# A change to a kernel

A Trainium2 kernel in raw Bass. Each change is traced through the code before it is run; then its result is given, and at the end why.

## The inputs

From the reference program:

~~~python
D_MODEL = 1024
BATCH = 1
SEQ = 128
DEPTH = 1
DEC_BATCH = 1
DEC_SEQ = 1024
PAST_LEN = 128
GRID_W = 64
EPS = 1e-6
NEG_INF = -1e30
N_BRANCH = 3
MIX_W = D_MODEL // 2
M_HEADS = 4
M_DH = MIX_W // M_HEADS
M_CHUNK = 128
C_GROUPS = 4
C_DG = MIX_W // C_GROUPS
C_CHUNK = 128
A_HEADS = 8
A_KV = 2
A_GROUP = A_HEADS // A_KV
A_DH = MIX_W // A_HEADS
A_KVW = A_KV * A_DH
WINDOW = 128
A_BLOCK = 128
ROPE_BASE = 10000.0
ROPE_AXIS = A_DH // 2
ROPE_FREQS = ROPE_AXIS // 2
N_KEYS = 128
N_EXPERTS = N_KEYS * N_KEYS
PEER_HEADS = 8
PEER_DK = 256
PEER_TOPK = 16
PEER_BLOCK = 128
IN_W = 7 * MIX_W + 4 * M_HEADS + 2 * A_KVW
kernel_name = 'hybrid_mlstm_gmlp_swa_peer_diffusion_step'
~~~

The reference program's inputs, by name, type and shape:

~~~text
x_prompt: float32 [1, 128, 1024]
x_sample: float32 [1, 1024, 1024]
cache_k: float32 [1, 1, 128, 2, 64]
cache_v: float32 [1, 1, 128, 2, 64]
state_C: float32 [1, 1, 2, 4, 128, 128]
state_n: float32 [1, 1, 2, 4, 128]
state_m: float32 [1, 1, 2, 4]
c: float32 [1, 1024]
c_ctx: float32 [1024]
w_ada: float32 [1, 1024, 6144]
b_ada: float32 [1, 6144]
g_norm1: float32 [1, 1024]
g_norm2: float32 [1, 1024]
w_in: float32 [1, 1024, 3856]
b_gates_m: float32 [1, 4, 4]
g_mlstm: float32 [1, 4, 128]
w_spatial: float32 [1, 4, 128, 128]
b_spatial: float32 [1, 4, 128]
sink: float32 [1, 8]
w_branch: float32 [1, 3, 512, 1024]
w_merge: float32 [1, 1024, 3072]
b_merge: float32 [1, 3072]
w_out: float32 [1, 1024, 1024]
w_peer_q: float32 [1, 1024, 2048]
peer_keys: float32 [1, 8, 2, 128, 128]
peer_u: float32 [1, 16384, 1024]
peer_v: float32 [1, 16384, 1024]
g_final: float32 [1024]
~~~

## The kernel

This version passes the check below. Parts that the changes do not touch are left out, as marked.

~~~python
from contextlib import ExitStack
import numpy as np
import concourse.bass as bass
from concourse import mybir
F32 = mybir.dt.float32
U32 = mybir.dt.uint32
# ... lines 7 to 12 stand in the diff
LAT = 8
TILES = 1 + LAT
EPS = 1e-6
MIX = D // 2
MH, MD = 4, 128
AH, AKV, AD = 8, 2, 64
IN_W = 7 * MIX + 4 * MH + 2 * AKV * AD
NEXP = 16384
PH, TOPK = 8, 16
PICKS = PH * TOPK
HP = 2 * PH
# ... lines 24 to 28 left out
        self.eng, self.sem, self.base, self.n, self.i, self.per = eng, sem, 0, 0, None, 0
# ... lines 30 to 37 left out
    def link(self, ins):
        ins.then_inc(self.sem, 1)
        self.n += 1
        self.eng.wait_ge(self.sem, self.value())
# ... lines 42 to 45 left out
def group_rows(h):
    kv = h // (AH // AKV)
    return slice(kv * AD, (kv + 1) * AD)
# ... lines 49 to 93 left out
def modulate(nc, T, keep):
    NB = MOD_FIRST
    with nc.cleanup_on_exit(), ExitStack() as ctx:
        sb = lambda n, s, d=F32: ctx.enter_context(nc.sbuf_tensor(n, s, d))
        sem = nc.alloc_semaphore
# ... lines 99 to 109 left out
        def _(sp):
            sp.dma_start(cond[:, 0, :], T["c_ctx"].rearrange("(k p) -> p k", p=P), allow_slow_non_contiguous=True).then_inc(cond_in, 16)
            sp.dma_start(cond[:, 1, :], T["c"][0].rearrange("(k p) -> p k", p=P), allow_slow_non_contiguous=True).then_inc(cond_in, 16)
            sp.dma_start(mod[:], T["b_ada"][:, 0:MOD_FIRST * 512].to_broadcast([2, MOD_FIRST * 512])).then_inc(bias_in, 16)
# ... lines 114 to 144 left out
        def _(dve):
            dve.wait_ge(bias_in, 16)
            with dve.Fori(0, NB // 2) as i:
                for u in range(2):
                    dve.wait_ge(prod, 2 * i + u + 1)
                    at = (2 * i + u) * 512
                    nc.vector.tensor_tensor(cols(mod, at, 512), ps[u][0:2, :], cols(mod, at, 512),
                                            ALU.add).then_inc(mod_done, 1)
def load_norm_rows(sp, T, scale_t, shift_t, gain_t, row, sc_col, sh_col, gain, done):
    sp.dma_start(scale_t, T["mod"][row:row + 1, sc_col * D:(sc_col + 1) * D].to_broadcast([P, D])).then_inc(done, 16)
    sp.dma_start(shift_t, T["mod"][row:row + 1, sh_col * D:(sh_col + 1) * D].to_broadcast([P, D])).then_inc(done, 16)
    sp.dma_start(gain_t, gain.to_broadcast([P, D])).then_inc(done, 16)
def project(nc, T, keep):
    with nc.cleanup_on_exit(), ExitStack() as ctx:
        sb = lambda n, s, d=F32: ctx.enter_context(nc.sbuf_tensor(n, s, d))
        sem = nc.alloc_semaphore
# ... lines 161 to 200 left out
        step = sem("pj_dve_step")
# ... lines 202 to 208 left out
        rank = [sum(c[2] == b[2] for c in ZB[:j + 1]) for j, b in enumerate(ZB)]
# ... lines 210 to 217 left out
        def _(sp):
# ... lines 219 to 222 left out
            sp.dma_start(gb[:], T["b_gates_m"].rearrange("a g h -> a (g h)").to_broadcast([P, 16])).then_inc(small_in, 16)
# ... lines 224 to 248 left out
        def _(pool):
# ... lines 250 to 259 left out
            for tile_, col in ((scale1, 1), (shift1, 0)):
                pool.dma_start(tile_[:], T["mod"][1:2, col * D:(col + 1) * D].to_broadcast([P, D])).then_inc(rows2_in, 16)
# ... lines 262 to 387 left out
        def _(dve):
# ... lines 389 to 394 left out
            def norm(t):
                dve.wait_ge(ss_done, t + 1)
                nc.vector.tensor_scalar(ss[:, 1:2], ss[:, 0:1], 1.0 / D, EPS, ALU.mult, ALU.add).then_inc(ms_done, 1)
                dve.wait_ge(rstd_done, t + 1)
                s.link(nc.vector.scalar_tensor_tensor(out=h[:], in0=x[:], scalar=ss[:, 2:3], in1=scale1[:], op0=ALU.mult, op1=ALU.mult))
                nc.vector.tensor_tensor(h[:], h[:], shift1[:], ALU.add).then_inc(h_done, 1)
            def tile(t, final=False):
# ... lines 402 to 410 left out
                heads = qka[:, 0:640].rearrange("p (h d) -> p h d", h=10)
                if is_first(t):
                    nc.vector.tensor_copy(paired(qr[:, 0:8, :]), heads[:, 0:8, :].rearrange("p (b a) d -> p b a d", b=2))
                    nc.vector.tensor_copy(qr[:, 8:10, :], heads[:, 8:10, :]).then_inc(qr_done, 1)
                else:
# ... lines 416 to 427 left out
                    nc.vector.tensor_tensor(qr[:, 8:10, :], rot_c[:, 8:10, :], turned_s[:, 8:10, :], ALU.add).then_inc(qr_done, 1)
                dve.wait_ge(ssv_done, t + 1)
                nc.vector.tensor_scalar(ss[:, 4:5], ss[:, 3:4], 1.0 / MIX, EPS, ALU.mult, ALU.add).then_inc(msv_done, 1)
# ... lines 431 to 457 left out
def mlstm(nc, T, keep):
    W = MD + 1
# ... lines 460 to 462 left out
    with nc.cleanup_on_exit(), ExitStack() as ctx:
        sb = lambda n, s, d=F32: ctx.enter_context(nc.sbuf_tensor(n, s, d))
        sem = nc.alloc_semaphore
# ... lines 466 to 523 left out
        step = sem("ml_dve_step")
        block = ctx.enter_context(nc.Block())
        def order(eng, cell, between=None, steps=None):
# ... lines 527 to 542 left out
        def _(sp):
# ... lines 544 to 574 left out
            for q in range(NM):
                sp.dma_start(mod_rows[q], T["b_ada"][:, (MOD_FIRST + q) * 512:(MOD_FIRST + q + 1) * 512].to_broadcast([2, 512])).then_inc(mod_bias_in, 16)
# ... lines 577 to 596 left out
        def _(pool):
# ... lines 598 to 604 left out
            for q in range(NM):
                pool.wait_ge(mod_read, q + 1)
                nc.gpsimd.tensor_tensor(mod_rows[q], mod_raw[:, q % 2, :], mod_rows[q], ALU.add).then_inc(mod_done, 1)
# ... lines 608 to 743 left out
        def _(dve):
# ... lines 745 to 748 left out
            nc.vector.tensor_tensor(log_f[:], log_f[:], tmp[:], ALU.subtract).then_inc(f_done, 1)
# ... lines 750 to 765 left out
            nc.vector.tensor_tensor(g[:], li[:], b[:], ALU.subtract).then_inc(g_done, 1)
# ... lines 767 to 803 left out
            def exponent(s, d, t):
# ... lines 805 to 807 left out
                nc.vector.scalar_tensor_tensor(out=arg[:].rearrange("p (h n) -> p h n", h=MH), in0=ps[0][:].rearrange("p (h n) -> p h n", h=MH),
                                               scalar=-1.0, in1=causal[:, d, :].unsqueeze(1).to_broadcast([P, MH, P]),
                                               op0=ALU.mult, op1=ALU.add).then_inc(arg_done, 1)
            def cell(s, n, d, t, following):
# ... lines 812 to 821 left out
                nc.vector.tensor_tensor(vw[:], v1[d][:], wt[:, :, e:e + 1].to_broadcast([P, MH, W]), ALU.mult).then_inc(vw_done, 1)
# ... lines 823 to 859 left out
def attend(nc, T, keep):
    with nc.cleanup_on_exit(), ExitStack() as ctx:
        sb = lambda n, s, d=F32: ctx.enter_context(nc.sbuf_tensor(n, s, d))
        sem = nc.alloc_semaphore
# ... lines 864 to 892 left out
        step, gain_done = sem("at_dve_step"), sem("at_gain_done")
# ... lines 894 to 902 left out
        def _(sp):
# ... lines 904 to 908 left out
            sp.dma_start(sink, T["sink"].to_broadcast([P, AH])).then_inc(small_in, 16)
# ... lines 910 to 912 left out
            sp.dma_start(gm[:], T["g_mlstm"].rearrange("a h n -> a (h n)").to_broadcast([P, MIX])).then_inc(gm_in, 16)
# ... lines 914 to 920 left out
            for s, unit in enumerate(weight_units()[0:W]):
# ... lines 922 to 928 left out
            for n, c in enumerate((2, 4, 3)):
# ... lines 930 to 952 left out
        def _(pe):
# ... lines 954 to 1000 left out
            for u in range(NH + 1):
# ... lines 1002 to 1007 left out
                for q, (at, kind, n) in enumerate(turns):
# ... lines 1009 to 1011 left out
        def _(act):
# ... lines 1013 to 1028 left out
            for u in range(NH + 1):
# ... lines 1030 to 1038 left out
                for q, (at, kind, n) in enumerate(turns):
# ... lines 1040 to 1045 left out
            for q, (at, kind, n) in enumerate(turns):
# ... lines 1047 to 1049 left out
        def _(dve):
            s_ = Steps(dve, step)
            dve.wait_ge(small_in, 48)
            dve.wait_ge(win_in[0], 16)
            def softmax(u):
# ... lines 1055 to 1060 left out
                s_.link(nc.vector.tensor_tensor(sm[u % 2][:, 0:w], ps_s[u % 3][:, 0:w], mask(u), ALU.add))
                s_.link(nc.vector.tensor_reduce(top[:, at:at + 1], sm[u % 2][:, 0:w], AX_X, ALU.max))
# ... lines 1063 to 1065 left out
            def squares(m):
                s_.link(nc.vector.tensor_tensor(hs[:], hd[:, 0, m * MIX:(m + 1) * MIX], hd[:, 1, m * MIX:(m + 1) * MIX], ALU.add))
                s_.link(nc.vector.tensor_tensor(sq[:], hs[:], hs[:], ALU.mult))
                s_.link(nc.vector.tensor_reduce(ms[:], sq[:].rearrange("p (h n) -> p h n", h=MH), AX_X, ALU.add))
                nc.vector.tensor_scalar(ms[:], ms[:], 1.0 / MD, EPS, ALU.mult, ALU.add).then_inc(ms_done, 1)
            def mixed(m):
                dve.wait_ge(rstd_done, m + 1)
                s_.link(nc.vector.tensor_tensor(hs[:].rearrange("p (h n) -> p h n", h=MH), hs[:].rearrange("p (h n) -> p h n", h=MH),
                                                rstd[:].unsqueeze(2).to_broadcast([P, MH, MD]), ALU.mult))
# ... lines 1075 to 1078 left out
            def differ(t):
                part = slice(t % 2 * AH, t % 2 * AH + AH)
                nc.vector.tensor_tensor(es[:, part], sink, top[:, part], ALU.subtract).then_inc(diff_done, 1)
            def mixed_a(t):
                part = slice(t % 2 * AH, t % 2 * AH + AH)
                dve.wait_ge(es_done, t + 1)
                s_.link(nc.vector.tensor_tensor(rec[:, part], es[:, part], total[:, part], ALU.add))
# ... lines 1086 to 1089 left out
                nc.vector.tensor_tensor(ya.rearrange("p (h n) -> p h n", h=AH), ps_o[:].rearrange("p (h n) -> p h n", h=AH),
                                        rec[:, part].unsqueeze(2).to_broadcast([P, AH, AD]), ALU.mult).then_inc(ya_done, 1)
            for u in range(NH):
# ... lines 1093 to 1097 left out
                    squares(GT * t + h // 2)
                if h in (2, 4, 6):
                    mixed(GT * t + h // 2 - 1)
                if h == AH - 1:
# ... lines 1102 to 1108 stand in the diff
        self.hold = sb(f"{name}_hold", [P, 2])
        self.v16 = sb(f"{name}_v16", [P, 2, TOPK])
        self.i16 = sb(f"{name}_i16", [P, 2, TOPK], U32)
        self.i16f = sb(f"{name}_i16f", [P, 2, TOPK])
        self.cand = sb(f"{name}_cand", [P, TOPK, TOPK])
        self.vs = sb(f"{name}_vs", [P, TOPK])
        self.ic = sb(f"{name}_ic", [P, TOPK], U32)
# ... lines 1116 to 1122 stand in the diff
        for r, v in zip(rows, values):
            last = nc.vector.max(v[:, 0:8], r)
        link(last)
        carry()
# ... lines 1127 to 1141 left out
    def counted(self, dve, step, number, done):
        count = [number * PICK + done]
        def link(ins):
            ins.then_inc(step, 1)
# ... lines 1146 to 1183 stand in the diff
    s_.link(nc.vector.reciprocal(tot[:], tot[:]))
    s_.link(nc.vector.tensor_tensor(gw, heads, tot[:].unsqueeze(2).to_broadcast([P, PH, TOPK]), ALU.mult))
GROUPS = ((0, 1, 2), (3, 4, 5), (6, 7, 8))
NG, GT = len(GROUPS), len(GROUPS[0])
GN = GT * P
NM, NO, NQ = 3 * DC, DC, HP
W = 5
# ... lines 1191 to 1196 left out
def load_unit(sp, T, keep, s, unit):
    kind, g, j = unit
    slot, into = keep.w_or_v[:, (s % W) * 1536:(s % W + 1) * 1536], keep.unit_in[s % W]
    if kind == "merge":
        blk, br = j // 3, j % 3
        at = br * D + blk * P
        sp.dma_start(slot[:, 0:D].rearrange("p (k n) -> p k n", k=DC),
                     T["w_merge"][0, :, at:at + P].rearrange("(k p) n -> p k n", p=P)).then_inc(into, 16)
        sp.dma_start(slot[:, D:D + MIX].rearrange("p (k n) -> p k n", k=4),
                     T["w_branch"][0, br, :, blk * P:(blk + 1) * P].rearrange("(k p) n -> p k n", p=P)).then_inc(into, 16)
    elif kind == "out":
        b, kp = j // 4, j % 4
        sp.dma_start(slot[:, 0:D].rearrange("p (k n) -> p k n", k=2),
                     T["w_out"][0, 2 * kp * P:(2 * kp + 2) * P, b * 512:(b + 1) * 512].rearrange("(k p) n -> p k n", p=P)).then_inc(into, 16)
    else:
        sp.dma_start(slot[:, 0:D].rearrange("p (k n) -> p k n", k=DC),
                     T["w_peer_q"][0, :, j * P:(j + 1) * P].rearrange("(k p) n -> p k n", p=P)).then_inc(into, 16)
def load_states(sp, T, keep, g, i):
    t, at = GROUPS[g][i], i * 20 * P
# ... lines 1216 to 1218 left out
    at = i * 20 * P + D + MIX
    sp.dma_start(keep.act_or_u[:, at:at + 2 * MIX], T["yt"][GROUPS[g][i]]).then_inc(keep.group_in, 16)
def load_row(sp, T, r, dst, c, into):
    sp.dma_start(dst, T["mod"][r:r + 1, c * D:(c + 1) * D].to_broadcast([P, D])).then_inc(into, 16)
def tail(nc, T, keep):
    GATHER = (0, 5, 6, 7, 8)
    DENSE = (1, 2, 3, 4)
# ... lines 1226 to 1228 left out
    ND = len(DENSE)
    NTOK = ND * P
    NCH = NEXP // P
    GC, OCT, BLK, HB = 4, 8, 16, 4
# ... lines 1233 to 1235 left out
    R = 8
    ROWS = 2 * PICKS
    NROW = len(GATHER) * ROWS
    pick_slot = ([40, 42, 44, 46, 48, 50, 52, 53] + [54, 55, 56, 57, 59, 60, 61, 62] + [63, 65, 66, 67, 68, 69, 70, 71]
                 + [88, 90, 92, 94, 96, 98, 99, 100] + [101, 102, 104, 105, 106, 108, 109, 110] + [113, 114, 115, 116, 117, 118, 128, 130])
    pick_tile = [t for t in (0, 1, 2, 3, 4, 5) for _ in range(PH)]
# ... lines 1242 to 1248 stand in the diff
    RD = R + 2
    NX = (N0 + R) // R * R
    slot_of = [n % R if n < NX else (n - NX) % RD for n in range(NROW)]
    filled = [slot_of[:n + 1].count(slot_of[n]) for n in range(NROW)]
    last_in = [max([m for m in range(max(0, n - RD), n) if slot_of[m] == slot_of[n]], default=-1) for n in range(NROW)]
# ... lines 1254 to 1272 left out
    PICK_GAP = 8
    pick_rows = {ROWS * (gi - 1) + 8 + 26 * j: (gi, j) for gi in range(2, len(GATHER)) for j in range(PH)}
    number_of = lambda gi, j: (ND + gi) * PH + j if gi else j
    def place(s):
        return GROUPS[units[s][1]]
    with nc.cleanup_on_exit(), ExitStack() as ctx:
        sb = lambda n, s, d=F32: ctx.enter_context(nc.sbuf_tensor(n, s, d))
        sem = nc.alloc_semaphore
# ... lines 1281 to 1309 left out
        heads = sb("tl_heads", [P, 4, 2, P])
# ... lines 1311 to 1313 left out
        picker = Picker(nc, sb, "tl_pk", keep.iota[:, 0:TOPK])
        e12 = [merged_or_w[:, 9 * GN + 3 * P:9 * GN + 5 * P].rearrange("p (a n) -> p a n", a=2), keep.spare[:, 0:2 * P].rearrange("p (a n) -> p a n", a=2)]
        exd = [w_or_v[:, W * 1536 + 3 * P:W * 1536 + 4 * P], keep.spare[:, 2 * P:3 * P]]
        gwd = keep.spare[:, 3 * P:4 * P].rearrange("p (h k) -> p h k", k=TOPK)
        minus = [keep.spare[:, (4 + b) * P:(5 + b) * P] for b in range(2)]
        pickt = [a.rearrange("p (a n) -> p a n", a=3) for a in (merged_or_w[:, 9 * GN:9 * GN + 3 * P], w_or_v[:, W * 1536:W * 1536 + 3 * P])]
        tot, gw = sb("tl_tot", [P, PH]), keep.spare2[:, 0:P].rearrange("p (h k) -> p h k", k=TOPK)
# ... lines 1321 to 1323 left out
        hold = sb("tl_hold", [P, 2])
# ... lines 1325 to 1335 left out
            sem(f"tl_{n}") for n in ("h_t", "h_out", "key_t", "key_out", "q_done", "qt_done", "s_done", "sc_done"))
        st_h2t = sem("tl_st_h2t")
        st_x1 = [sem(f"tl_st_x1{b}") for b in range(GT)]
        st_h2 = [sem(f"tl_st_h2{b}") for b in range(2)]
# ... lines 1340 to 1345 stand in the diff
        h2g_in, x1_in, x1d_in, h2t_in, end_in, gate2_in = (
            sem(f"tl_{n}") for n in ("h2g_in", "x1_in", "x1d_in", "h2t_in", "end_in", "gate2_in"))
        exd_in, exd_done, gwd_done, pk_t, pk_out, a_done, b_done, b_half, gm_done, g_out = (
            sem(f"tl_{n}") for n in ("exd_in", "exd_done", "gwd_done", "pk_t", "pk_out", "a_done", "b_done", "b_half", "gm_done", "g_out"))
# ... lines 1350 to 1357 left out
        endms_done, endrstd_done, fin_done, stored, step = (sem(f"tl_{n}") for n in ("endms", "endrstd", "fin", "stored", "step"))
# ... lines 1359 to 1363 left out
        both = lambda a: slice(a % 2 * AH, a % 2 * AH + AH)
        one = lambda u: slice(u // AH % 2 * AH + u % AH, u // AH % 2 * AH + u % AH + 1)
        half_of = lambda gi: ((gi + 1) % 2) * PICKS
        mslot = lambda g, k: 8 if k == 0 and g > 0 else k
        score_of = lambda g, h, i: (g * PH + h) * GT + i
        dense_before = [sum(t in DENSE for q in GROUPS[:g] for t in q) for g in range(NG + 1)]
        @block.sync
        def _(sp):
# ... lines 1372 to 1393 left out
            def load_head(number):
                t, h = pick_tile[number], number % PH
                if number >= 4:
                    sp.wait_ge(picked, number - 3)
                o = score_of(t // GT, h, t % GT)
                sp.wait_ge(st_sc[o % 3], 16 * (o // 3) + 16)
                sp.dma_start(heads[:, number % 4].rearrange("p a n -> p (a n)"), T["sc"][t, h]).then_inc(head_in[number % 4], 16)
# ... lines 1401 to 1408 left out
            def load_g(o, b):
                if o >= 2:
                    sp.wait_ge(w_done, OCT * (o - 1))
                part = slice(16 * b, 16 * b + 16)
# ... lines 1413 to 1415 left out
            sp.dma_start(gain2, T["g_norm2"].to_broadcast([P, D])).then_inc(gain_in, 16)
            sp.dma_start(keep.iota[:], T["const_iota"]).then_inc(iota_in, 16)
            for t in range(GT):
                load_x(t)
            last_merge = {units.index(("merge", g, NM - 1)) + i: (g + 1, i) for g in range(NG - 1) for i in range(GT)}
            for d in range(NU):
# ... lines 1422 to 1451 left out
                if kind == "query" and j == 0:
                    for i, t in enumerate(GROUPS[g]):
                        if t in DENSE:
                            sp.wait_ge(h_out, 2 * t + 2)
                            sp.dma_start(T["h2t"][t].rearrange("p (k n) -> p k n", k=DC), merged[:, 0:DC, i * P:(i + 1) * P]).then_inc(st_h2t, 16)
                for number, slot in enumerate(pick_slot):
                    if slot == d + 2:
                        load_head(number)
# ... lines 1460 to 1466 stand in the diff
                if kind == "query" and g == NG - 1 and j == 4:
                    sp.wait_ge(st_h2t, 16 * ND)
                    for i, t in enumerate(DENSE):
                        sp.dma_start(h2t[:, :, i * P:(i + 1) * P], T["h2t"][t].rearrange("p (k n) -> p k n", k=DC)).then_inc(h2t_in, 16)
# ... lines 1471 to 1484 left out
            for k in range(3):
                sp.wait_ge(st_sc[k], 16 * TILES * PH // 3)
            for b in range(2):
                sp.wait_ge(g_stored[b], 16 * ND * P // BLK // 2)
            sp.wait_ge(s_done, TILES * PH)
            load_g(0, 1)
            load_u(3)
            sp.dma_start(gate2, T["mod"][0:1, 5 * D:6 * D].to_broadcast([P, D])).then_inc(end_in, 16)
            sp.dma_start(gfin, T["g_final"].rearrange("(a d) -> a d", a=1).to_broadcast([P, D])).then_inc(end_in, 16)
            sp.dma_start(acc[:], T["x1"][GATHER[0]]).then_inc(x1_in, 16)
            load_v(2)
            load_v(3)
            loads = {step_of(ROWS * gi + PICKS) + 3: gi + 1 for gi in range(1, len(GATHER) - 1)}
            ends = {step_of(ROWS * (gi + 1)) + 3: gi for gi in range(len(GATHER) - 1)}
            for s in range(NCH):
# ... lines 1500 to 1507 left out
                if s in loads:
                    gi = loads[s]
                    sp.wait_ge(dots_done, gi)
                    sp.dma_start(h2g[:], T["h2"][GATHER[gi]]).then_inc(h2g_in, 16)
                if s in ends:
                    gi = ends[s]
                    sp.wait_ge(fin_done, gi + 1)
                    sp.dma_start(y_of(GATHER[gi]), x1g if gi else acc[:]).then_inc(stored, 16)
                    if gi == 0:
                        sp.dma_start(gate2, T["mod"][1:2, 5 * D:6 * D].to_broadcast([P, D])).then_inc(gate2_in, 16)
                    sp.wait_ge(stored, 16 * gi + 16)
                    sp.dma_start(x1g, T["x1"][GATHER[gi + 1]]).then_inc(x1_in, 16)
            sp.wait_ge(act_done, NCH)
            flat = h2t.rearrange("p k n -> p (k n)")
            for i in range(ND):
                sp.dma_start(flat[:, i * D:(i + 1) * D], T["x1"][DENSE[i]]).then_inc(x1d_in, 16)
            sp.wait_ge(fin_done, len(GATHER))
            sp.dma_start(y_of(GATHER[-1]), x1g).then_inc(stored, 16)
            for i in range(ND):
                sp.wait_ge(fin_done, len(GATHER) + 1 + i)
                sp.dma_start(y_of(DENSE[i]), flat[:, i * D:(i + 1) * D]).then_inc(stored, 16)
            sp.wait_ge(stored, 16 * TILES)
        @block.gpsimd
        def _(pool):
# ... lines 1532 to 1541 left out
            def gather(n):
                gi, k = n // ROWS, n % ROWS
                if gi == 0 and k < PICKS and k % TOPK == 0:
                    pool.wait_ge(picked, k // TOPK + 1)
                if k == 0 and gi > 0:
                    pool.wait_ge(picked, number_of(gi, PH - 1) + 1)
# ... lines 1548 to 1555 left out
                at = half_of(gi) + k
                nc.gpsimd.indirect_dma_start(ring[slot_of[n]], None, table[0], bass.IndirectOffsetOnAxis(
                    ap=keep.ids[:, at:at + 1], axis=0)).then_inc(row_in[slot_of[n]], 16)
            def load_head(number, t, h):
                pool.wait_ge(picked, number - 3)
                pool.dma_start(heads[:, number % 4].rearrange("p a n -> p (a n)"), T["sc"][t, h]).then_inc(late_head_in[number % 4], 16)
            def weigh(s):
                pool.wait_ge(geld_done, s + 1)
# ... lines 1564 to 1571 stand in the diff
                kind, g, j = units[s]
                if kind == "out" and j == NO - 1:
                    for i in range(GT):
                        rsqrt(GT * g + i)
            s = 0
            for n in range(sent, NROW):
                while s < NCH and (step_rows[s - GC] if s >= GC else FIRST_ADD - 6 * (GC - s)) + RD <= n:
                    weigh(s)
                    s += 1
# ... lines 1581 to 1586 stand in the diff
                    load_head(number_of(gi, j), GATHER[gi], j)
            while s < NCH:
                weigh(s)
                s += 1
            for f in range(len(GATHER) - 1, TILES):
                end_rsqrt(f)
        @block.tensor
        def _(pe):
# ... lines 1595 to 1629 left out
            def merge_unit(s, g, j):
# ... lines 1631 to 1643 left out
                if g > 0 and j == 3:
                    pe.wait_ge(sc_done, GT * PH * g)
# ... lines 1646 to 1703 left out
            def query_unit(s, g, j):
# ... lines 1705 to 1717 left out
                if j == NQ - 1:
                    scores(g, PH - 1)
# ... lines 1720 to 1732 left out
            def turn_keys():
                pe.wait_ge(keep.keys_in, 16)
                for b in range(4):
                    for a in range(4):
                        tr = nc.tensor.transpose(ps[:, 4 + b, a * P:(a + 1) * P], keep.keyr[:, 4 * b + a, :], ident[:])
# ... lines 1738 to 1743 stand in the diff
                if c >= 2:
                    pe.wait_ge(g_out, c - 1)
                for a in range(3):
                    src = e12[i % 2][:, a, :] if a < 2 else gwd.rearrange("p h k -> p (h k)")
                    tr = nc.tensor.transpose(ps[:, 6 + c % 2, a * P:(a + 1) * P], src, ident[:])
                tr.then_inc(pk_t, 1)
# ... lines 1750 to 1794 left out
            def values(v):
# ... lines 1796 to 1804 left out
                for c in range(GC):
                    slot = (GC * g + c) % (2 * GC)
                    for b in range(2):
                        mm = nc.tensor.matmul(ps_o[v % 2][:, b, :], w[:, slot, i * P:(i + 1) * P], vch[:, slot, b * 512:(b + 1) * 512],
# ... lines 1809 to 1814 left out
            pe.wait_ge(sc_done, TILES * PH)
# ... lines 1816 to 1826 left out
        def _(act):
            def exponentials(gi):
                at = half_of(gi)
                nc.scalar.activation(keep.ex[:, at:at + PICKS], keep.ex[:, at:at + PICKS], ACT.Exp).then_inc(ex_done, 1)
# ... lines 1831 to 1839 left out
            def turned_h2(t):
                at = slice((t % GT) * P, (t % GT + 1) * P)
# ... lines 1842 to 1844 left out
            def queries(g, j):
# ... lines 1846 to 1849 left out
                if j >= 4:
                    act.wait_ge(s_done, GT * (PH * g + (j - 4) // 2 + 1))
                elif g > 0:
                    act.wait_ge(s_done, GT * PH * g)
# ... lines 1854 to 1856 left out
                if j == NQ - 1:
                    score_rows(g, PH - 1)
            def score_rows(g, h):
                for i, t in enumerate(GROUPS[g]):
# ... lines 1861 to 1871 left out
            def pick_rows_out(i):
                act.wait_ge(pk_t, i + 1)
# ... lines 1874 to 1877 left out
            def hot_cols(n):
# ... lines 1879 to 1884 left out
                for u in range(HB):
                    t = HB * b + u
                    a = nc.scalar.activation(hot[:, n % 2, 1, u, :], keep.iota[:], ACT.Abs, bias=pickt[i % 2][:, 1, t:t + 1], scale=-1.0)
# ... lines 1888 to 1917 left out
            def at_sink(a):
                act.wait_ge(fdiff_done, a + 1)
                nc.scalar.activation(es[:, both(a)], es[:, both(a)], ACT.Exp).then_inc(fes_done, 1)
# ... lines 1921 to 1927 left out
            for s in range(NU + 2):
# ... lines 1929 to 1935 left out
                if s in share_slot:
                    i = share_slot[s]
                    act.wait_ge(exd_in, i + 1)
                    nc.scalar.activation(exd[i % 2][:, 0:PICKS], exd[i % 2][:, 0:PICKS], ACT.Exp).then_inc(exd_done, 1)
                if s == pick_slot[PH - 1] + 2:
# ... lines 1941 to 1975 left out
            gelu_at = {step_of(ROWS * gi + PICKS): gi for gi in range(1, len(GATHER))}
            exp_at = {step_of(ROWS * (gi - 1) + 8 + 26 * (PH - 1)) + 3: gi for gi in range(2, len(GATHER))}
# ... lines 1978 to 1997 left out
        def _(dve):
            s_ = Steps(dve, step)
            def product(g, j):
# ... lines 2001 to 2009 left out
                else:
# ... lines 2011 to 2014 left out
                    nc.vector.tensor_tensor(into, into, gate[:, br, :], ALU.add).then_inc(sum_done, 1)
            def scale_rows():
                s_.link(nc.vector.scalar_tensor_tensor(out=scale2, in0=scale2, scalar=1.0, in1=gain2, op0=ALU.add, op1=ALU.mult))
            def add_mixed(t):
# ... lines 2019 to 2024 left out
                for b in range(2):
                    at, y = slice(b * 512, (b + 1) * 512), ps[:, 2 * i + b, :]
                    dve.wait_ge(o_done, NO * g + 4 * b + 4)
                    s_.link(nc.vector.tensor_tensor(y, y, gate1[:, at], ALU.mult))
                    nc.vector.tensor_tensor(x[:, at], x[:, at], y, ALU.add).then_inc(y_read, 1)
            def mean_square(t):
# ... lines 2031 to 2035 left out
                nc.vector.tensor_scalar(ss[:, i, 1:2], ss[:, i, 0:1], 1.0 / D, EPS, ALU.mult, ALU.add).then_inc(ms_done, 1)
            def modulated(t):
# ... lines 2038 to 2049 left out
                nc.vector.tensor_tensor(into, into, shift2, ALU.add).then_inc(h2_done, 1)
            def dot(n):
# ... lines 2052 to 2054 left out
                if k == 0 and gi == 1:
                    dve.wait_ge(sc_done, TILES * PH)
# ... lines 2057 to 2061 left out
            def add_row(n):
# ... lines 2063 to 2066 left out
                nc.vector.scalar_tensor_tensor(out=into, in0=ring[slot_of[n]], scalar=wts[:, k:k + 1],
                                               in1=into, op0=ALU.mult, op1=ALU.add).then_inc(used, 1)
            def weights_of(gi):
                dve.wait_ge(used, ROWS * gi + PICKS)
                s_.link(nc.vector.memset(ps_row if gi else x1g, 0.0))
                nc.vector.memset(hold[:, 1:2], 0.0).then_inc(dots_done, 1)
                dve.wait_ge(ex_done, gi + 1)
                sum_to_one(nc, s_, keep.ex[:, half_of(gi):half_of(gi) + PICKS], tot, gw)
                dve.wait_ge(gelu_done, gi + 1)
                s_.link(nc.vector.tensor_tensor(wts, gelu, gw.rearrange("p h k -> p (h k)"), ALU.mult))
            def finish(f, made, total, x2):
                s_.link(nc.vector.tensor_tensor(total, made, gate2, ALU.mult))
                s_.link(nc.vector.tensor_tensor(x2, total, x2, ALU.add))
                s_.link(nc.vector.scalar_tensor_tensor(out=total, in0=x2, scalar=1.0, in1=x2, op0=ALU.mult, op1=ALU.mult,
                                                       accum_out=ss[:, 0, 0:1]))
# ... lines 2082 to 2113 stand in the diff
                dve.wait_ge(exd_done, i + 1)
                if i >= 1:
                    dve.wait_ge(pk_t, i)
                heads_ = exd[i % 2][:, 0:PICKS].rearrange("p (h k) -> p h k", k=TOPK)
                s_.link(nc.vector.tensor_reduce(tot[:], heads_, AX_X, ALU.add))
                s_.link(nc.vector.reciprocal(tot[:], tot[:]))
                nc.vector.tensor_tensor(gwd, heads_, tot[:].unsqueeze(2).to_broadcast([P, PH, TOPK]), ALU.mult).then_inc(gwd_done, 1)
            def hot_rows(n):
# ... lines 2122 to 2125 left out
                if n >= NCOL:
                    for u in range(HB):
                        t = HB * b + u
                        nc.vector.tensor_scalar(hot[:, n % 2, 1, u, :], keep.iota[:], pickt[i % 2][:, 1, t:t + 1], pickt[i % 2][:, 2, t:t + 1],
                                                ALU.is_equal, ALU.mult)
                first = pickt[i % 2][:, 0, HB * b:HB * (b + 1)]
                nc.vector.tensor_tensor(hot[:, n % 2, 0], keep.iota[:].unsqueeze(1).to_broadcast([P, HB, P]),
                                        first.unsqueeze(2).to_broadcast([P, HB, P]), ALU.is_equal).then_inc(a_done, 1)
            def add_dense(v):
# ... lines 2135 to 2142 left out
                else:
                    dve.wait_ge(add_done, v - GC + 1)
                    nc.vector.tensor_tensor(dacc[:, i, :], dacc[:, i, :], made, ALU.add).then_inc(add_done, 1)
            def at_softmax(u):
# ... lines 2147 to 2152 left out
                s_.link(nc.vector.tensor_tensor(keep.sm[u % 2], ps[:, 4 + u % 2, :], win_of(u // AH), ALU.add))
                s_.link(nc.vector.tensor_reduce(top[:, one(u)], keep.sm[u % 2], AX_X, ALU.max))
# ... lines 2155 to 2157 left out
            def at_differ(a):
                nc.vector.tensor_tensor(es[:, both(a)], sink, top[:, both(a)], ALU.subtract).then_inc(fdiff_done, 1)
            def at_mixed(a):
                dve.wait_ge(fes_done, a + 1)
                s_.link(nc.vector.tensor_tensor(rec[:, both(a)], es[:, both(a)], total[:, both(a)], ALU.add))
                s_.link(nc.vector.reciprocal(rec[:, both(a)], rec[:, both(a)]))
# ... lines 2164 to 2166 left out
                nc.vector.tensor_tensor(keep.ya.rearrange("p (h n) -> p h n", h=AH), ps[:, 7, :].rearrange("p (h n) -> p h n", h=AH),
                                        rec[:, both(a)].unsqueeze(2).to_broadcast([P, AH, AD]), ALU.mult).then_inc(fya_done, 1)
            dve.wait_ge(iota_in, 16)
            for s in range(NU):
# ... lines 2171 to 2180 left out
                for number, slot in enumerate(pick_slot):
                    if slot == s:
                        t, h = pick_tile[number], number % PH
                        if t in DENSE:
                            pick_dense(number, DENSE.index(t), h, hots)
                        else:
                            pick_gather(number, GATHER.index(t), h, hots)
# ... lines 2188 to 2215 left out
            for n in range(N0, NROW):
                gi, k = n // ROWS, n % ROWS
                if k < PICKS:
                    dot(n)
                else:
# ... lines 2221 to 2235 stand in the diff
                    weights_of(gi)
                if k == ROWS - 1:
                    dve.wait_ge(used, n + 1)
                    dve.wait_ge(x1_in, 16 * gi + 16)
# ... lines 2240 to 2255 left out
            for i in range(ND):
                finish(len(GATHER) + i, dacc[:, i, :], dacc[:, i, :], h2t.rearrange("p k n -> p (k n)")[:, i * D:(i + 1) * D])
SCRATCH = {"mod": [2, 6 * D], "ht": [TILES, P, D], "kv": [TILES, P, 2 * MIX], "og": [TILES, P, MIX],
           "qat": [TILES, P, 4 * P], "qkt": [TILES, P, 2 * MIX], "yct": [TILES, P, MIX],
           "yt": [TILES, P, 2 * MIX], "h2t": [TILES, P, D], "x1": [TILES, P, D], "h2": [TILES, P, D],
           "sc": [TILES, PH, P, 2 * P], "g": [32, P, 16 * P]}
# ... lines 2262 to 2266 left out
    keep.kat = late[:, 0:(TILES + 1) * P]
    keep.va = late[:, (TILES + 1) * P:FREE].rearrange("p (t n) -> p t n", t=TILES + 1)
    keep.ckt = late[:, FREE:FREE + P]
    keep.cv = late[:, FREE + 2 * P:FREE + 3 * P]
    keep.win_mid, keep.win_end = (late[:, FREE + a * P:FREE + (a + 4) * P] for a in (3, 7))
    keep.qat = [late[:, FREE + a * P:FREE + (a + 4) * P] for a in (11, 19)]
    keep.sm, keep.pr, keep.pt = ([late[:, FREE + (b + 4 * u) * P:FREE + (b + 4 * u + 4) * P] for u in range(2)] for b in (27, 35, 43))
    keep.ya, keep.yat = (late[:, FREE + a * P:FREE + (a + 4) * P] for a in (51, 55))
    small = FREE + 59 * P
    keep.sink = late[:, small:small + AH]
    keep.top, keep.ntop, keep.total, keep.es, keep.rec = (late[:, small + AH + 2 * a * AH:small + AH + (2 * a + 2) * AH] for a in range(5))
def trunk(nc, ins, outs, phases=99, debug=False):
# ... lines 2279 to 2281 left out
    keep = Keep()
    with nc.cleanup_on_exit(), ExitStack() as ctx:
        keep.w_in = [nc.alloc_semaphore(f"w_in{k}") for k in range(DC)]
        keep.ident = ctx.enter_context(nc.sbuf_tensor("ident", [P, P], F32))
        keep.iota = ctx.enter_context(nc.sbuf_tensor("iota", [P, P], F32))
        keep.ids = ctx.enter_context(nc.sbuf_tensor("ids", [P, 2 * PICKS], U32))
        keep.ex = ctx.enter_context(nc.sbuf_tensor("ex", [P, 2 * PICKS], F32))
        with ExitStack() as weights:
# ... lines 2290 to 2292 left out
            with ExitStack() as mixer:
# ... lines 2294 to 2308 left out
                keep.unit_in = [nc.alloc_semaphore(f"unit_in{k}") for k in range(W)]
# ... lines 2310 to 2333 left out
~~~

## The check

Each version is built for the chip and then run in the instruction-level simulator with its race detector on. The run must end, and the outputs must be finite and agree with the reference within bounds. A version can fail by a data race, a semaphore race, a deadlock, NaN or inf, wrong values, a read of memory that it has not written, or a refusal by the build. The simulator fills memory that was never written with NaN and refuses most reads of bytes that still belong to an earlier tile.

## Change 1, to the kernel above

~~~diff
--- before.py
+++ after.py
@@ -7,6 +7,7 @@
 ALU = mybir.AluOpType
 ACT = mybir.ActivationFunctionType
 AX_X = mybir.AxisListType.X
+AX_XY = mybir.AxisListType.XY
 P = 128
 D = 1024
 DC = D // P
@@ -1102,7 +1103,7 @@
                     differ(t)
             mixed_a(GT - 1)
 TOP16 = 5
-PICK = 2 * TOP16 + 6
+PICK = 2 * TOP16 + 3
 class Picker:
     def __init__(self, nc, sb, name, iota):
         self.nc, self.iota = nc, iota
@@ -1116,7 +1117,6 @@
         self.part = sb(f"{name}_part", [P, 2, TOPK], U32)
         self.partf = sb(f"{name}_partf", [P, 2, TOPK])
         self.oh = sb(f"{name}_oh", [P, 2, TOPK, TOPK])
-        self.e12 = sb(f"{name}_e12", [P, 2, TOPK])
     def top16(self, link, rows, values, indices):
         nc = self.nc
         carry = lambda: nc.vector.memset(self.hold[:, 0:1], 0.0)
@@ -1146,38 +1146,40 @@
             count[0] += 1
             dve.wait_ge(step, count[0])
         return link
-    def halves_of(self, dve, step, number, halves):
+    def halves_of(self, dve, step, picked, number, halves, scaled):
         nc, link = self.nc, self.counted(dve, step, number, 0)
         nc.vector.memset(self.hold[:, 0:1], 0.0)
         self.top16(link, halves, [self.v16[:, a, :] for a in range(2)], [self.i16[:, a, :] for a in range(2)])
-        nc.vector.tensor_copy(self.i16f[:], self.i16[:])
+        dve.wait_ge(picked, number)
+        if scaled:
+            nc.vector.tensor_scalar(self.i16f[:, 0, :], self.i16[:, 0, :], float(P), None, ALU.mult)
+            nc.vector.tensor_copy(self.i16f[:, 1, :], self.i16[:, 1, :])
+        else:
+            nc.vector.tensor_copy(self.i16f[:], self.i16[:])
         square = [P, TOPK, TOPK]
         link(nc.vector.tensor_tensor(self.cand[:], self.v16[:, 0, :].unsqueeze(2).to_broadcast(square),
                                      self.v16[:, 1, :].unsqueeze(1).to_broadcast(square), ALU.add))
-    def best_of(self, dve, step, number, shifted):
+    def best_of(self, dve, step, parted, number, shifted):
         nc, link = self.nc, self.counted(dve, step, number, TOP16 + 1)
         nc.vector.memset(self.hold[:, 0:1], 0.0)
         self.top16(link, [self.cand[:].rearrange("p a b -> p (a b)")], [self.vs[:]], [self.ic[:]])
-        nc.vector.tensor_tensor(shifted, self.vs[:], self.vs[:, 0:1].to_broadcast([P, TOPK]), ALU.subtract)
-    def places_of(self, dve, step, number, ids, picked, keep_e12=None):
-        nc, link = self.nc, self.counted(dve, step, number, 2 * TOP16 + 1)
         nc.vector.tensor_scalar(self.part[:, 0, :], self.ic[:], 4, None, ALU.logical_shift_right)
         link(nc.vector.tensor_scalar(self.part[:, 1, :], self.ic[:], TOPK - 1, None, ALU.bitwise_and))
         link(nc.vector.tensor_copy(self.partf[:], self.part[:]))
         both = [P, 2, TOPK, TOPK]
-        link(nc.vector.tensor_tensor(self.oh[:], self.partf[:].unsqueeze(3).to_broadcast(both),
-                                     self.iota.unsqueeze(1).unsqueeze(1).to_broadcast(both), ALU.is_equal))
-        link(nc.vector.tensor_tensor(self.oh[:], self.oh[:], self.i16f[:].unsqueeze(2).to_broadcast(both), ALU.mult))
+        nc.vector.tensor_tensor(self.oh[:], self.partf[:].unsqueeze(3).to_broadcast(both),
+                                self.iota.unsqueeze(1).unsqueeze(1).to_broadcast(both), ALU.is_equal).then_inc(parted, 1)
+        nc.vector.tensor_tensor(shifted, self.vs[:], self.vs[:, 0:1].to_broadcast([P, TOPK]), ALU.subtract)
+    def places_of(self, pool, step, parted, number, ids, picked, keep_e12=None):
+        nc = self.nc
+        both = [P, 2, TOPK, TOPK]
+        pool.wait_ge(parted, number + 1)
+        nc.gpsimd.tensor_tensor(self.oh[:], self.oh[:], self.i16f[:].unsqueeze(2).to_broadcast(both), ALU.mult).then_inc(step, 1)
+        pool.wait_ge(step, number + 1)
         if keep_e12 is not None:
-            link(nc.vector.tensor_reduce(keep_e12, self.oh[:], AX_X, ALU.add))
-            nc.vector.memset(self.hold[:, 0:1], 0.0).then_inc(picked, 1)
-            dve.wait_ge(picked, number + 1)
-            return
-        link(nc.vector.tensor_reduce(self.e12[:], self.oh[:], AX_X, ALU.add))
-        nc.vector.scalar_tensor_tensor(out=ids, in0=self.e12[:, 0, :], scalar=float(P), in1=self.e12[:, 1, :],
-                                       op0=ALU.mult, op1=ALU.add).then_inc(picked, 1)
-        dve.wait_ge(picked, number + 1)
-        nc.vector.memset(self.hold[:, 1:2], 0.0)
+            nc.gpsimd.tensor_reduce(keep_e12, self.oh[:], AX_X, ALU.add).then_inc(picked, 1)
+        else:
+            nc.gpsimd.tensor_reduce(ids, self.oh[:].rearrange("p a k j -> p k a j"), AX_XY, ALU.add).then_inc(picked, 1)
 def sum_to_one(nc, s_, ex, tot, gw):
     heads = ex.rearrange("p (h k) -> p h k", k=TOPK)
     s_.link(nc.vector.tensor_reduce(tot[:], heads, AX_X, ALU.add))
@@ -1242,7 +1244,7 @@
     share_slot = {64: 0, 73: 1, 103: 2, 112: 3}
     dots_in = {**{s: 4 for s in range(72, 78)}, 78: 2, 79: 2, 81: 3, 82: 5, 83: 4, 84: 4, 85: 4, 86: 6, 87: 6, 88: 3,
                **{s: 3 for s in range(89, 98, 2)}, 90: 5, 92: 6, 94: 6, 96: 6, 97: 4, 98: 4, 103: 5, 107: 5, 111: 6, 112: 6,
-               **{s: 5 for s in range(120, 124)}, **{s: 4 for s in range(124, 128)}, 128: 2, 129: 6, 130: 2,
+               **{s: 4 for s in range(120, 124)}, **{s: 3 for s in range(124, 127)}, 128: 2, 129: 6, 130: 2,
                **{s: 4 + s % 2 for s in range(131, 144)}}
     dots_before = [sum(c for s, c in dots_in.items() if s < slot) for slot in range(NU + 1)]
     N0 = dots_before[NU]
@@ -1340,6 +1342,7 @@
         st_sc = [sem(f"tl_st_sc{k}") for k in range(3)]
         head_in = [sem(f"tl_head_in{b}") for b in range(4)]
         late_head_in = [sem(f"tl_late_head_in{b}") for b in range(4)]
+        parted, place_step = sem("tl_parted"), sem("tl_place_step")
         picked, pick_step, used, dots_done, gelu_done, ex_in, ex_done = (
             sem(f"tl_{n}") for n in ("picked", "pick_step", "used", "dots_done", "gelu_done", "ex_in", "ex_done"))
         row_in = [sem(f"tl_row_in{k}") for k in range(RD)]
@@ -1460,7 +1463,7 @@
                 if d == 66:
                     sp.wait_ge(st_h2[0], 16)
                     sp.dma_start(h2g[:], T["h2"][GATHER[0]]).then_inc(h2g_in, 16)
-                if d == 124:
+                if d == 131:
                     sp.wait_ge(dots_done, 1)
                     sp.wait_ge(st_h2[GATHER[1] % 2], 16 * (GATHER[1] // 2 + 1))
                     sp.dma_start(h2g[:], T["h2"][GATHER[1]]).then_inc(h2g_in, 16)
@@ -1564,8 +1567,20 @@
                 pool.wait_ge(gp_in[(s // OCT) % 2], 32 * (s // (2 * OCT)) + 32)
                 into = w[:, s % (2 * GC), :].rearrange("p (b t) -> p b t", t=BLK)
                 nc.gpsimd.tensor_tensor(into, into, gp[:, (s // OCT) % 2, :, s % OCT, :], ALU.mult).then_inc(w_done, 1)
+            def places(number, t, h):
+                if t in DENSE:
+                    i, at = DENSE.index(t), slice(h * TOPK, (h + 1) * TOPK)
+                    if h == 0 and i >= 2:
+                        pool.wait_ge(pk_t, i - 1)
+                    picker.places_of(pool, place_step, parted, number, None, picked, e12[i % 2][:, :, at])
+                else:
+                    at = half_of(GATHER.index(t)) + h * TOPK
+                    picker.places_of(pool, place_step, parted, number, keep.ids[:, at:at + TOPK], picked)
             sent = 0
             for s in range(NU):
+                for number, slot in enumerate(pick_slot):
+                    if slot == s:
+                        places(number, pick_tile[number], number % PH)
                 while s > pick_slot[0] and sent < dots_before[s + 1] + R:
                     gather(sent)
                     sent += 1
@@ -1581,6 +1596,10 @@
                 if n % ROWS == RD and n >= ROWS:
                     end_rsqrt(n // ROWS - 1)
                 gather(n)
+                behind = n - RD - 3 - PICK_GAP
+                if behind in pick_rows:
+                    gi, j = pick_rows[behind]
+                    places(number_of(gi, j), GATHER[gi], j)
                 ahead = n - RD - 4 + 12
                 if ahead in pick_rows:
                     gi, j = pick_rows[ahead]
@@ -1738,6 +1757,7 @@
                     tr.then_inc(key_t, 1)
             def turn_picks(i):
                 pe.wait_ge(gwd_done, i + 1)
+                pe.wait_ge(picked, PH * (pick_tile.index(DENSE[i]) // PH + 1))
                 c = turn_at[i]
                 if i == 0:
                     pe.wait_ge(fy_out, NLATE)
@@ -2082,32 +2102,31 @@
                 nc.vector.tensor_scalar(ss[:, 0, 1:2], ss[:, 0, 0:1], 1.0 / D, EPS, ALU.mult, ALU.add).then_inc(endms_done, 1)
                 dve.wait_ge(endrstd_done, f + 1)
                 nc.vector.scalar_tensor_tensor(out=x2, in0=x2, scalar=ss[:, 0, 2:3], in1=gfin, op0=ALU.mult, op1=ALU.mult).then_inc(fin_done, 1)
-            def first_pick(number):
+            def first_pick(number, scaled):
                 b = number % 4
                 first = len(pick_slot)
                 if number < first:
                     dve.wait_ge(head_in[b], 16 * (number // 4) + 16)
                 else:
                     dve.wait_ge(late_head_in[b], 16 * ((number - first) // 4) + 16)
-                picker.halves_of(dve, pick_step, number, [heads[:, b, a, :] for a in range(2)])
-            def pick(number, shifted, between, ids=None, keep_e12=None):
-                first_pick(number)
+                picker.halves_of(dve, pick_step, picked, number, [heads[:, b, a, :] for a in range(2)], scaled)
+            def pick(number, shifted, between, scaled):
+                first_pick(number, scaled)
                 if between:
                     hot_rows(between[0])
-                picker.best_of(dve, pick_step, number, shifted)
+                picker.best_of(dve, pick_step, parted, number, shifted)
                 for n in between[1:]:
                     hot_rows(n)
-                picker.places_of(dve, pick_step, number, ids, picked, keep_e12)
             def pick_dense(number, i, h, between):
                 at = slice(h * TOPK, (h + 1) * TOPK)
                 if h == 0 and i >= 2:
                     dve.wait_ge(pk_t, i - 1)
-                pick(number, exd[i % 2][:, at], between, keep_e12=e12[i % 2][:, :, at])
+                pick(number, exd[i % 2][:, at], between, False)
                 if h == PH - 1:
                     nc.vector.memset(hold[:, 0:1], 0.0).then_inc(exd_in, 1)
             def pick_gather(number, gi, h, between):
                 at = slice(half_of(gi) + h * TOPK, half_of(gi) + (h + 1) * TOPK)
-                pick(number, keep.ex[:, at], between, ids=keep.ids[:, at])
+                pick(number, keep.ex[:, at], between, True)
                 if h == PH - 1:
                     nc.vector.memset(hold[:, 0:1], 0.0).then_inc(ex_in, 1)
             def share(i):
@@ -2221,15 +2240,11 @@
                     add_row(n)
                 if n in pick_rows:
                     gj, h = pick_rows[n]
-                    first_pick(number_of(gj, h))
+                    first_pick(number_of(gj, h), True)
                 if n - PICK_GAP in pick_rows:
                     gj, h = pick_rows[n - PICK_GAP]
                     at = half_of(gj) + h * TOPK
-                    picker.best_of(dve, pick_step, number_of(gj, h), keep.ex[:, at:at + TOPK])
-                if n - 2 * PICK_GAP in pick_rows:
-                    gj, h = pick_rows[n - 2 * PICK_GAP]
-                    at = half_of(gj) + h * TOPK
-                    picker.places_of(dve, pick_step, number_of(gj, h), keep.ids[:, at:at + TOPK], picked)
+                    picker.best_of(dve, pick_step, parted, number_of(gj, h), keep.ex[:, at:at + TOPK])
                     if h == PH - 1:
                         nc.vector.memset(hold[:, 0:1], 0.0).then_inc(ex_in, 1)
                 if k == PICKS - 1:
~~~

### Trace

1. The diff in order.
 - `AX_XY` is added.
 - `PICK` drops from 16 to 13.
 - `self.e12` is removed.
 - `halves_of` gains `dve.wait_ge(picked, number)` and a scaled `i16f[:, 0]`.
 - `best_of` takes over `part`, `partf` and the one-hot `oh`, with an increment of `parted`.
 - `places_of` moves to Pool: a multiply in `oh`, then a reduce into `e12` or `ids`.
 - `dots_in` is thinned at slots 120 to 127.
 - Semaphores `parted` and `place_step` are new.
 - The SP load of `h2g` moves from d 124 to d 131.
 - Pool gets `places` in the unit loop and in the row loop.
 - PE gets a wait on `picked` in `turn_picks`.
 - DVE loses its `places_of` calls.

2. Count of `pick_step`. `halves_of` links five in `top16` and one for `cand`: 6. `best_of` starts at `number * PICK + 6`, links five more, then `part` and `partf`: 13. `PICK` is 10 + 3 = 13. For number 1 the first wait is 14, directly after 13, so the count is continuous.

3. Are `oh` and `i16f` safe with a single copy? DVE writes `i16f` for number m only after `picked >= m`, which is the reduce of m-1 on Pool. `oh` of m is written later still. For m = 0 the value 0 passes. Pool reads after `parted >= m+1`, raised by the `oh` instruction. `i16f` was written before a linked `cand` and all links of `best_of`. Both directions are ordered.

4. Pool against itself. The multiply increments `place_step`, Pool waits for `number + 1`, and then the reduce reads `oh`. The Trainium skill's GPSIMD page warns that Pool program order is no barrier between cores; here the semaphore closes it, and the partitions are the same anyway. Each of these semaphores is raised only by compute instructions of one engine, so no wait can be met by different increments.

5. Are the values right? The old id was `128*e1 + e2`. In the gather case `i16f[:, 0]` carries 128 times the index; the view `p a k j -> p k a j` is [128,16,2,16], and XY sums over a and j. Each k gives 128*i1 + i2, at most 16383, exact in fp32, written to the U32 `ids` slice [128,16]. The dense case is unscaled, reducing [128,2,16,16] into [128,2,16] of `e12`, as before. `True` and `False` are passed to match.

6. Is each operand legal on Pool? `oh`, `i16f`, `e12` and `ids` are all SBUF, so the PSUM ban does not apply. The skill names free-axis reduction as DVE's job but states no ban for Pool. Would the builder object to an add reduction into U32? `ids` is a 4-byte integer, and no printed line shows a refusal. This remains a modest residual risk.

7. Unit loop on Pool. At s = 40 it runs `places(0)`. At s = 41 gathers 0 to 7 start; `gather(0)` waits `picked >= 1`, already queued on the same engine before it. Rows 16k need `picked >= k+1`, up to 8, reached by slot 53, while dots begin at 72. Gathers sent in slot s go to `dots_before[s+1] + 8 - 1`, so the used row they need lies at or before slot s. No cycle with a later slot's pick arises.

8. Can Pool's `rsqrt` after an out unit block a place that DVE needs? With 24 merge, 8 out and 16 query units per group in that order, the last out units are slots 31, 79 and 127. After 79 the next pick is 88. After 127 come 128 (number 46) and 130 (number 47). Pick 46 needs place 45, queued at slot 118. Pick 47 needs place 46, behind `rsqrt` of slot 127. The lines placing `mean_square` are left out, but the query at slot 128 needs all modulated rows, which suggests they precede slot 130. No printed line makes a cycle.

9. Dots schedule. The first 128 dots end at slot 112 as before. Then 4*4 + 3*3 = 25, then 2+6+2 = 10, then 59 for slots 131 to 143: N0 = 222. `NX` = 230//8*8 = 224. Pool sends up to row 229 in the unit loop; rows 224 to 229 take slots 0 to 5. Slots 8 and 9 are first used by rows 232 and 233, after the unit loop. `last_in[224]` is 216, `last_in[229]` is 221, and `last_in[234]` is 224, so ring reuse is tracked. Slot 127 is absent as 113 to 119 already were. The guard for slots 8 and 9 is in left-out lines.

10. Row loop, first trip. Row r = 264 is gi 2, j 0, number 48. DVE runs halves at 264 and best at 272. With RD = 10, Pool runs `places` at n = r + 21 = 285, after `gather(285)`, whose slot needs row 275 consumed. `parted` 49 is already raised by then. DVE's next halves at 290 waits `picked >= 49`, which depends only on row 275. `weigh` before n = 285 depends on `step_rows[s-GC] <= 275`, earlier than 290. The loop does not close on itself.

11. Last of a tile: j = 7, r = 446, places at 467. `gather(512)` waits `picked >= 56`; number 55 is already queued. For gi 4, r = 958 and places at 979, before 1024 and well before 1280. All entries are emitted.

12. `ids` overwrite. gi 2 uses the half of gi 0. At n = 285 Pool has waited for row 275, so gathers of rows below 256 have landed and finished reading `ids`. That closes the Pool write against its own DMA reads.

13. Head buffers. SP and Pool reload slot number % 4 after `picked >= number - 3`, meaning place number-4 is done, later than the DVE reads. The late load comes at n = r + 2, well after that place was queued, so the self-wait is satisfiable.

14. `e12` and PE. With `e12` now written by Pool, `gwd_done` alone would leave some of its writes without cover. The new wait gives 16, 24, 32 and 40 for dense i 0 to 3, exactly the ends of tiles 1 to 4. Reuse at i >= 2 is guarded on Pool by `pk_t >= i - 1`.

15. `exd` and `ex`. `shifted` is now followed, with no `places_of` between, by a `hold` memset raising `exd_in` or `ex_in`. The skill states the VectorE queue is strict FIFO; its warning concerns a following DVE read, and the memset reads nothing. ACT reads only after that increment.

16. The SP move to d 131 still waits `dots_done` and the `h2` store, and `h2g` is next read at row 256, beyond N0. It is harmless.

17. Forecast: a pass. The riskiest new access is Pool's read and rewrite of the single `oh`, closed by `dve.wait_ge(picked, number)` and `pool.wait_ge(parted, number + 1)`. What remains is the U32 reduce at build time and unseen schedule lines.

Verdict before the run: it passes the check (chance of passing: 73 in 100).

### Result

The version was refused by the build.

~~~text
ValueError: Not accumulating in float32! This might be a precision bug. Fix or silence `with nc.allow_low_precision(reason=...):`
  line 1533, in tail: @block.gpsimd
  line 1583, in _: places(number, pick_tile[number], number % PH)
  line 1578, in places: picker.places_of(pool, place_step, parted, number, keep.ids[:, at:at + TOPK], picked)
  line 1182, in places_of: nc.gpsimd.tensor_reduce(ids, self.oh[:].rearrange("p a k j -> p k a j"), AX_XY, ALU.add).then_inc(picked, 1)
~~~

## Trying a fix

The message refuses an add reduction whose output is not float32. Its line 1182 is the gather branch of `places_of`, reached through 1578 and 1583 for the first pick, a gather tile. There `tensor_reduce` sums float32 `oh` straight into `ids`, a slice of `keep.ids`, declared `U32`. The change set this off: before it, `tensor_reduce` filled the float32 `self.e12`, and an elementwise instruction made the U32 ids. Step 6 raised this risk but left it open. The repair tried here is to reduce into float32 and convert afterwards, on Pool. That adds a dependency inside a gather place, so `place_step` must rise twice there and once in a dense place. The wait `number + 1` then no longer fits, and a running count has to replace it. The dense reduce writes float32 `e12` and needs no cure.

~~~diff
--- before.py
+++ after.py
@@ -1118,4 +1118,6 @@
         self.partf = sb(f"{name}_partf", [P, 2, TOPK])
         self.oh = sb(f"{name}_oh", [P, 2, TOPK, TOPK])
+        self.idf = sb(f"{name}_idf", [P, TOPK])
+        self.placed = 0
     def top16(self, link, rows, values, indices):
         nc = self.nc
@@ -1175,10 +1177,14 @@
         both = [P, 2, TOPK, TOPK]
         pool.wait_ge(parted, number + 1)
-        nc.gpsimd.tensor_tensor(self.oh[:], self.oh[:], self.i16f[:].unsqueeze(2).to_broadcast(both), ALU.mult).then_inc(step, 1)
-        pool.wait_ge(step, number + 1)
+        def link(ins):
+            ins.then_inc(step, 1)
+            self.placed += 1
+            pool.wait_ge(step, self.placed)
+        link(nc.gpsimd.tensor_tensor(self.oh[:], self.oh[:], self.i16f[:].unsqueeze(2).to_broadcast(both), ALU.mult))
         if keep_e12 is not None:
             nc.gpsimd.tensor_reduce(keep_e12, self.oh[:], AX_X, ALU.add).then_inc(picked, 1)
         else:
-            nc.gpsimd.tensor_reduce(ids, self.oh[:].rearrange("p a k j -> p k a j"), AX_XY, ALU.add).then_inc(picked, 1)
+            link(nc.gpsimd.tensor_reduce(self.idf[:], self.oh[:].rearrange("p a k j -> p k a j"), AX_XY, ALU.add))
+            nc.gpsimd.tensor_copy(ids, self.idf[:]).then_inc(picked, 1)
 def sum_to_one(nc, s_, ex, tot, gw):
     heads = ex.rearrange("p (h k) -> p h k", k=TOPK)
~~~

The reduce now ends in float32, and `tensor_copy` converts whole numbers up to 16383 exactly. `picked` rises only after that copy. The next write of `idf` follows `parted`, which follows DVE's wait on `picked`, so one copy suffices. `idf` takes 64 bytes per partition where the removed `e12` took 128. What remains is a refusal of a free-axis reduce on Pool that this message hid, the conversion on Pool, or an unseen schedule fault. Chance of passing: 66 in 100.

The patched version was refused by the build.

~~~text
AssertionError: assertion failed: (engine == EngineType::DVE &&
matches!(axis, AxisListType::X | AxisListType::XY | AxisListType::XYZ |
AxisListType::XYZW)) ||
(engine == EngineType::Pool &&
matches!(axis, AxisListType::C | AxisListType::XYZWC))
  line 1539, in tail: @block.gpsimd
  line 1589, in _: places(number, pick_tile[number], number % PH)
  line 1584, in places: picker.places_of(pool, place_step, parted, number, keep.ids[:, at:at + TOPK], picked)
  line 1187, in places_of: link(nc.gpsimd.tensor_reduce(self.idf[:], self.oh[:].rearrange("p a k j -> p k a j"), AX_XY, ALU.add))
~~~

### A second try, on top of the first

The first fault is gone, and another that it hid now shows. The message allows a reduce over X or XY on DVE only, and on Pool only over C or XYZWC. Line 1187 is the gather's float32 reduce with `AX_XY` on Pool. The dense reduce with `AX_X` into `keep_e12` breaks the same rule and would be refused next. The change set both off by moving the reduces from DVE to Pool. A repair that keeps the place on Pool needs elementwise adds: for a gather the two halves of `oh` are added first, then the 16 columns fold to 8, 4, 2 and 1. Each fold reads what the one before wrote, so each takes a link, and the running count keeps `place_step` right for both kinds: 4 rises in a dense place, 6 in a gather.

~~~diff
--- before.py
+++ after.py
@@ -8,5 +8,4 @@
 ACT = mybir.ActivationFunctionType
 AX_X = mybir.AxisListType.X
-AX_XY = mybir.AxisListType.XY
 P = 128
 D = 1024
@@ -1182,8 +1181,14 @@
             pool.wait_ge(step, self.placed)
         link(nc.gpsimd.tensor_tensor(self.oh[:], self.oh[:], self.i16f[:].unsqueeze(2).to_broadcast(both), ALU.mult))
+        cells = self.oh[:, :, :, :]
+        if keep_e12 is None:
+            cells = self.oh[:, 0:1, :, :]
+            link(nc.gpsimd.tensor_tensor(cells, cells, self.oh[:, 1:2, :, :], ALU.add))
+        for n in (8, 4, 2):
+            link(nc.gpsimd.tensor_tensor(cells[:, :, :, 0:n], cells[:, :, :, 0:n], cells[:, :, :, n:2 * n], ALU.add))
         if keep_e12 is not None:
-            nc.gpsimd.tensor_reduce(keep_e12, self.oh[:], AX_X, ALU.add).then_inc(picked, 1)
+            nc.gpsimd.tensor_tensor(keep_e12.unsqueeze(3), cells[:, :, :, 0:1], cells[:, :, :, 1:2], ALU.add).then_inc(picked, 1)
         else:
-            link(nc.gpsimd.tensor_reduce(self.idf[:], self.oh[:].rearrange("p a k j -> p k a j"), AX_XY, ALU.add))
+            link(nc.gpsimd.tensor_tensor(self.idf[:].unsqueeze(1).unsqueeze(3), cells[:, :, :, 0:1], cells[:, :, :, 1:2], ALU.add))
             nc.gpsimd.tensor_copy(ids, self.idf[:]).then_inc(picked, 1)
 def sum_to_one(nc, s_, ex, tot, gw):
~~~

No Pool reduce is left, and every add has the same form as the multiply, which was built before the refused line. Each sum of 16 has one nonzero term at most, so folding stays exact. The folds overwrite `oh` only between `parted` and `picked`, where DVE leaves it alone. The risks are the shape of the one-column views, the U32 copy on Pool, and races or waits in the moved schedule, which no run has reached yet. Chance of passing: 70 in 100.

The patched version passed the check.

The run confirms that both refusals are gone and that the check passes; the patched version was not run on a chip. The patch cures the fault for the check: sums end in float32 without a Pool reduce. It gives up the single reduction for four adds in a dense place and five adds and a copy in a gather. Three statements need correcting. "needs no cure" is false of the dense reduce, which the second rule forbids too. "so each takes a link" is false of the last dense add, which raises `picked` itself. "Each sum of 16 has one nonzero term at most" is false of a gather: once the halves of `oh` are added, a row can hold two nonzero terms, 128 times one index and the other index. Their sum is a whole number of at most 16383, so the folds are exact all the same.

## Why change 1 failed

Two rules of the builder decide the case, and both come from its messages. An add reduction has to end in float32 unless it stands inside `nc.allow_low_precision(reason=...)`, which the message offers; the rule looks at the output's dtype and not at how small or exact the values are. A reduction over free axes alone, such as X or XY, is accepted on DVE and refused on Pool, whatever its dtype; Pool may reduce only over C or XYZWC.

The old code met both rules. It reduced on DVE into float32, and `scalar_tensor_tensor`, an elementwise op that the passing kernel was allowed to write into U32, made the ids.

On a chip. The build refuses this version, so no program exists and nothing reaches a chip.

The trace in hindsight. Step 6 went wrong twice. It asked "Would the builder object to an add reduction into U32?" and answered "no printed line shows a refusal". In the printed lines before the change no add `tensor_reduce` writes an integer tile, so this was a new kind of access. It also passed the reduce on Pool because the skill "states no ban for Pool". The Trainium skill's GPSIMD page gives reduction along the free dimension to VectorE, and no printed line before the change reduces on Pool, so that risk deserved weight of its own. Step 5 showed that the values are exact, which does not decide whether the builder accepts the instruction. Step 17 named just the U32 half as the risk at build time.

Step 4's "the partitions are the same anyway" is sound here, as both operands start at partition 0. Step 9's N0 recounts correctly: 128 + 25 + 10 + 59 = 222. Step 8 rested partly on a supposed order of the unit kinds and on what it "suggests", which is no proof. The patched version keeps that schedule and passed the check, so the simulator found no deadlock there.

To carry over. When a change moves or merges a `tensor_reduce`, check two things before its values: that the new engine may reduce over that axis, since this builder refuses reductions over free axes alone on Pool, and that an add reduction writes float32, however small and exact the values are, or is deliberately placed inside `nc.allow_low_precision`.
